# A change to a kernel

A Trainium2 kernel in raw Bass. Each change is traced through the code before it is run; then its result is given, and at the end why.

## The inputs

From the reference program:

~~~python
D_MODEL = 2048
BATCH = 1
SEQ = 256
DEPTH = 1
CTX_LEN = 256
GRID_W = 64
GLA_HEADS = 4
GLA_V_WIDTH = D_MODEL // 2
GLA_K_WIDTH = GLA_V_WIDTH // 2
GLA_HEAD_K = GLA_K_WIDTH // GLA_HEADS
GLA_HEAD_V = GLA_V_WIDTH // GLA_HEADS
GLA_GATE_RANK = 16
GLA_GATE_TEMP = 16.0
GLA_CHUNK = 64
HY_WIDTH = D_MODEL // 2
HY_EMB_DIM = 33
HY_FILTER_HIDDEN = 64
HY_N_INNER = 2
HY_FAST_DECAY = 0.3
HY_SLOW_DECAY = 1.5
HY_DECAY_TARGET = 1e-2
FFN_HIDDEN = ((8 * D_MODEL // 3 + 255) // 256) * 256
NORM_EPS = 1e-6
IN_SIZES = (GLA_K_WIDTH, GLA_K_WIDTH, GLA_V_WIDTH, GLA_GATE_RANK, GLA_GATE_RANK,
            GLA_V_WIDTH, 3 * HY_WIDTH, 2 * D_MODEL)
IN_WIDTH = sum(IN_SIZES)
IN_OFFSETS = tuple(sum(IN_SIZES[:i + 1]) for i in range(len(IN_SIZES) - 1))
CTX_COL_START = IN_SIZES[0]
CTX_COL_END = sum(IN_SIZES[:5])
kernel_name = "hybrid_gla_hyena_dit_layer"
~~~

The reference program's inputs, by name, type and shape:

~~~text
x: float32 [1, 256, 2048]
c: float32 [1, 2048]
ctx: float32 [1, 256, 2048]
c_ctx: float32 [2048]
w_ada: float32 [1, 2048, 12288]
b_ada: float32 [1, 12288]
norm_pre_mix: float32 [1, 2048]
norm_post_mix: float32 [1, 2048]
norm_pre_ffn: float32 [1, 2048]
norm_post_ffn: float32 [1, 2048]
w_in: float32 [1, 2048, 10272]
gla_wg_f: float32 [1, 16, 512]
gla_bg_f: float32 [1, 512]
gla_wg_b: float32 [1, 16, 512]
gla_bg_b: float32 [1, 512]
gla_norm: float32 [1, 256]
hy_short_w: float32 [1, 3, 3072]
hy_short_b: float32 [1, 3072]
hy_emb_w: float32 [1, 33, 64]
hy_emb_b: float32 [1, 64]
hy_mlp_w: float32 [1, 2, 64, 64]
hy_mlp_b: float32 [1, 2, 64]
hy_freq: float32 [1, 3, 64]
hy_out_w: float32 [1, 64, 2048]
hy_skip: float32 [1, 1024]
p_gla: float32 [1, 1024, 2048]
p_hy: float32 [1, 1024, 2048]
w_out: float32 [1, 2048, 2048]
ffn_gate: float32 [1, 2048, 5632]
ffn_up: float32 [1, 2048, 5632]
ffn_down: float32 [1, 5632, 2048]
~~~

## The kernel

This version passes the check below. Parts that the changes do not touch are left out, as marked.

~~~python
import math
from contextlib import ExitStack
import numpy as np
import concourse.bass as bass
from concourse import mybir
D, SEQ, CTX = 2048, 256, 256
HEADS, DK, DV, RANK = 4, 128, 256, 16
KW_, VW_ = HEADS * DK, HEADS * DV
CHUNK, TEMP = 64, 16.0
HY, EMB, HID = 1024, 33, 64
FFN = 5632
EPS = 1e-6
P = 128
# ... lines 14 to 18 left out
K_ID, K_ONE, K_TRI, K_TRC, K_REL, K_FWD = 0, 128, 256, 640, 896, 1408
K_SEL = K_FWD + 512
K_END = K_SEL + 32
def layer(nc, x, c, ctxt, c_ctx, w_ada, b_ada, n_pre_mix, n_post_mix, n_pre_ffn, n_post_ffn, w_in,
# ... lines 23 to 27 left out
    MUL, ADD, SUB = ALU.mult, ALU.add, ALU.subtract
    es = ExitStack()
    with es:
        def sem(name):
            return es.enter_context(nc.semaphore(name))
        KB = 1024
        O_RAW, O_HI, O_A2, O_ACC, O_GB = 0, 32 * KB, 48 * KB, 56 * KB, 64 * KB
        O_HX, O_RC, O_M, O_C = 72 * KB, 104 * KB, 136 * KB, 192 * KB
        O_COL = O_C + K_END * 4
# ... lines 37 to 42 left out
        def at(name, off, shape, dt=f32):
            return nc.alloc_sbuf_tensor_at(name, shape, dt, offset=BASE + off)
# ... lines 45 to 48 left out
        hi_w = at("hi_w", O_RC + 16 * KB, [P, 4, 1024], f32r)
        hi_end = at("hi_end", O_M + 16 * KB, [P, 2, 1024], f32r)
        a2raw = at("a2raw", O_A2, [P, 2, 1024])
        acc = at("acc", O_ACC, [P, D])
        grow = at("grow", O_GB, [P, D])
        hxc = at("hxc", O_HX, [P, 2, KD, 512], f32r)
        hx, hc = hxc[:, 0], hxc[:, 1]
        ada_raw = [at(f"ada_raw{i}", O_M + o * KB, [P, 4, 512]) for i, o in enumerate((0, 8, 48))]
# ... lines 57 to 60 left out
        filt_f = at("filt_f", O_RC + 8 * KB, [P, HY])
        filt_b = at("filt_b", O_RC + 12 * KB, [P, HY])
        kk = at("kk", O_RC + 16 * KB, [P, 2, 2, HY])
        toks = at("toks", O_M + 16 * KB, [P, 4, D])
        outw = at("outw", O_RC + 24 * KB, [P, HY])
# ... lines 66 to 71 left out
        junk = at("junk", O_GB, [P, D])
        junkc = at("junkc", O_HX + 16 * KB, [P, D])
# ... lines 74 to 80 left out
        kk2 = at("kk2", O_M, [P, 2, 2, HY])
        kl = at("kl", O_M + 16 * KB, [P, 2, KW_])
        vl = at("vl", O_M + 20 * KB, [P, 2, VW_])
        kc = at("kc", O_M + 28 * KB, [P, 2, KW_])
        lr = at("lr", O_M + 32 * KB, [P, 512])
        qt = at("qt", O_M + 36 * KB, [P, HEADS, SEQ])
        vc = at("vc", O_M + 40 * KB, [P, 2, VW_])
        g = at("g", O_M + 40 * KB, [P, 8, SEQ])
        lac = at("lac", O_M + 48 * KB, [P, 2, 1024])
        otok = at("otok", O_M + 48 * KB, [P, 2, HEADS, DV])
        ot = at("ot", O_M + 48 * KB, [P, 8, SEQ])
        so = at("so", O_COL + 1664, [P, 2, 2, HEADS])
        modq = at("modq", O_COL + 1664, [P, 2, 4])
        la = at("la", O_RC, [P, 2, 1024])
        s0 = at("s0", O_RC + 8 * KB, [P, 8, DV])
        ks = at("ks", O_RC + 16 * KB, [P, 2, 2, KW_])
        kt = at("kt", O_RC + 24 * KB, [P, HEADS, SEQ])
        osq = at("osq", O_RC + 28 * KB, [P, 2, DV])
        t_a = at("t_a", O_M, [P, 2, 1024])
        t_b = at("t_b", O_M + 8 * KB, [P, 2, 1024])
        ex = at("ex", O_M, [P, 2, 2, 2, P])
        qq = at("qq", O_M + 4 * KB, [P, 2, 2, 2, P])
        sn = at("sn", O_M + 8 * KB, [P, 2, 3, DV])
        sm = at("sm", O_M + 14 * KB, [P, 2, 2, P])
# ... lines 105 to 108 left out
        u_ = at("u", O_M + 28 * KB, [P, 8, SEQ])
        x0 = at("x0", O_M + 20 * KB, [P, 8, SEQ])
        ut = at("ut", O_RC + 16 * KB, [P, 2, HY])
        yhy = at("yhy", O_M + 40 * KB, [P, 8, SEQ])
        inv = at("inv", O_M + 16 * KB, [P, 2, SEQ])
        tf = at("tf", O_GB, [P, 4, 512])
        ab = at("ab", O_RC + 24 * KB, [P, 2, 2, 512])
        kb = at("kb", O_RC + 12 * KB, [P, 2, 512])
        mg = at("mg", O_RC, [P, 32, SEQ])
        ohl = at("ohl", O_M, [P, 8, 512], f32r)
        yhl = at("yhl", O_M + 20 * KB, [P, 8, 512], f32r)
        mer = at("mer", O_HX, [P, KD, 512], f32r)
        evh = at("evh", O_M + 36 * KB, [P, 2, SEQ])
        pa = at("pa", O_M + 38 * KB, [P, 2, SEQ])
        pb = at("pb", O_M + 40 * KB, [P, 2, SEQ])
        evc = at("evc", O_EVC, [P, 2, SEQ])
        x1 = at("x1", O_RC, [P, 2, D])
        xn = at("xn", O_M, [P, 2, D])
# ... lines 127 to 132 stand in the diff
        yo = at("yo", O_HX, [P, 2, D])
        junk2 = at("junk2", O_M, [P, 2, D])
        cp = at("cp", O_C, [P, K_END])
        col1 = at("col1", O_COL, [P, P])
# ... lines 137 to 141 left out
        st = at("st", O_COL + 1472, [P, 40])
        eps = at("eps", O_COL + 1632, [P, 1])
        ident = cp[:, K_ID:K_ID + P]
        ones = cp[:, K_ONE:K_ONE + P]
# ... lines 146 to 154 left out
        def bank(b, n=1):
            return ps[:, 512 * b:512 * (b + n)]
        def halves(b, part):
            return bank(b, 2).rearrange("p (t h n) -> p t h n", t=2, h=2)[:, :, part, :]
        kk_dram = nc.dram_tensor("kk_dram", [P, 4 * HY], f32, kind="Internal").ap()
        s_emb, s_fwd = sem("s_emb"), sem("s_fwd")
        s_vec = sem("s_vec")
        s_zero = sem("s_zero")
        s_x, s_ctx = sem("s_x"), [sem(f"s_ctx{i}") for i in range(2)]
        s_rms, s_norm = sem("s_rms"), sem("s_norm")
        s_lrw, s_tri = sem("s_lrw"), sem("s_tri")
        s_win = sem("s_win")
        ada_in = [sem(f"ada_in{i}") for i in range(3)]
        ada_mm, ada_rows = sem("ada_mm"), sem("ada_rows")
        ada_cols, ada_mod = sem("ada_cols"), sem("ada_mod")
        turned, evt_done, hx_done = sem("turned"), sem("evt_done"), sem("hx_done")
        flt_pe, flt_dve = sem("flt_pe"), sem("flt_dve")
        spec_pe, spec_act = sem("spec_pe"), sem("spec_act")
        kv_pe, kv_ev, kv_ev0 = sem("kv_pe"), sem("kv_ev"), sem("kv_ev0")
        s_id, s_vec0, s_vec1 = sem("s_id"), sem("s_vec0"), sem("s_vec1")
        t_sem = {e: sem(f"start_{e}") for e in "pda"}
        kvw_in = [sem(f"kvw_in{i}") for i in range(5)]
        w_in_s = [sem(f"w_in{i}") for i in range(RING)]
        hi_done, lo_done, mm_done = sem("hi_done"), sem("lo_done"), sem("mm_done")
        ev_act, ev_dve, gate_done = sem("ev_act"), sem("ev_dve"), sem("gate_done")
        x_sem = {e: sem(f"step_{e}") for e in "pda"}
        a2_in = [sem(f"a2_in{i}") for i in range(2)]
        a2_done = sem("a2_done")
        s_wgz, s_kks, s_kkl, s_inv = sem("s_wgz"), sem("s_kks"), [sem(f"s_kkl{i}") for i in range(2)], sem("s_inv")
        s_row = [sem(f"s_row{i}") for i in range(4)]
# ... lines 185 to 197 stand in the diff
        c_act, c_dve, c_pe = sem("c_act"), sem("c_dve"), sem("c_pe")
        NKV = 24
        GROUPS = ([("q", i, 4) for i in range(2)] + [("g", i, 4) for i in range(4)]
                  + [("zh", i, 4) for i in (4, 5, 6, 7, 8, 9, 10, 11, 0, 1, 2, 3)]
# ... lines 202 to 261 left out
        RESULTS = [(0, 0, 1024), (0, 1024, D), (1, 0, 1024), (1, 1024, 1536), (1, 1536, D)]
# ... lines 263 to 273 left out
        START = [("turn", 0, "pda"), ("turn", 1, "pd")]
# ... lines 275 to 315 left out
        def _(sp):
            sp.dma_start(toks[:, 0:2, :], x.rearrange("(t p) n -> p t n", p=P)).then_inc(s_x, 16)
            ada = w_ada[:, 0:2 * D].rearrange("(k p) (c n) -> p k c n", p=P, c=2)
            def ada_load(n):
                if n >= 3:
                    sp.wait_ge(ada_mm, n - 2)
                for c_ in range(2):
                    sp.dma_start(ada_raw[n % 3][:, :, 256 * c_:256 * (c_ + 1)],
                                 ada[:, 4 * (n % 4):4 * (n % 4) + 4, c_,
                                     256 * (n // 4):256 * (n // 4 + 1)]).then_inc(ada_in[n % 3], 16)
            def weight_load(uu):
                if NKV + 5 <= uu < NKV + RING:
                    sp.wait_ge(a2_done, 32)
                    sp.wait_ge(ada_cols, NB + 1)
                elif NKV <= uu < NKV + 5:
                    unit_done(sp, max(u for u in range(NKV) if slot_of(u) == uu - NKV))
                elif uu >= NKV + RING:
                    unit_done(sp, uu - RING)
                elif uu >= 5:
                    unit_done(sp, uu - 5)
                srcw, kt_n = unit_source(uu)
                dst = raw[:, slot_of(uu), :].rearrange("p (k n) -> p k n", k=kt_n)
                sp.dma_start(dst, srcw).then_inc(arrival(uu)[0], 16)
# ... lines 339 to 343 left out
            sp.dma_start(toks[:, 2, :], ctxt[0:P, :]).then_inc(s_ctx[0], 16)
            weight_load(2)
            sp.dma_start(toks[:, 3, :], ctxt[P:2 * P, :]).then_inc(s_ctx[1], 16)
            for b in range(NB - 1):
# ... lines 348 to 352 left out
                if b == 0:
                    for half in range(2):
                        sp.dma_start(outw[HID * half:HID * (half + 1), :],
                                     out_w[:, HY * half:HY * (half + 1)]).then_inc(s_win, 16)
                    sp.dma_start(win[:], k_win.rearrange("(t p) n -> p t n", p=P)
                                 ).then_inc(s_win, 16)
                weight_load(3 * b + 5)
                if b == 1:
                    sp.dma_start(lrw[:], w_in.rearrange("(k p) n -> p k n", p=P)
# ... lines 362 to 366 left out
            with sp.Fori(0, NG // 2) as it:
                for j in range(16):
                    w3 = (gate3, up3)[j // 4 % 2]
                    sp.wait_ge(mm_done, it * 16 + (NM + j - RING + 1))
                    sp.dma_start(raw[:, (NM + j) % RING, :].rearrange("p (k n) -> p k n", k=4),
# ... lines 372 to 374 left out
            with sp.Fori(0, FFN // P // 4) as it:
                for j in range(8):
                    sp.wait_ge(mm_done, it * 8 + (NM + NF + j - RING + 1))
                    sp.dma_start(raw[:, (NM + NF + j) % RING, :],
                                 w_down[bass.ds(it * 512 + P * (j // 2), P),
# ... lines 380 to 386 stand in the diff
        def _(pool):
            for v, r0, nr in ((b_ada[:, 0:2 * D], 32, 32), (b_ada[:, 3 * D:5 * D], 64, 32),
                              (n_pre_mix, 96, 16), (n_pre_ffn, 112, 16)):
                pool.dma_start(vrow1[r0:r0 + nr, :], v.rearrange("a (r n) -> (a r) n", n=P)
                               ).then_inc(s_vec0, 16)
            ada = w_ada.rearrange("(k p) n -> p k n", p=P)
            def a2_load(a):
                if a >= 2:
                    pool.wait_ge(a2_done, a - 1)
                r = a % 32
                if a < 32:
                    c0, k, dst = 3 * D + 1024 * (a // 16), a % 16, a2k[:, a % 2, :]
                else:
                    c0, k, dst = D * A2_CHUNK[a // 32] + 1024 * (r % 2), r // 2, a2raw[:, a % 2, :]
# ... lines 401 to 437 left out
            pool.dma_start(grow[:], b_ada[:, 2 * D:3 * D].broadcast_to([P, D])).then_inc(s_row[0], 16)
# ... lines 439 to 441 left out
            pool.dma_start(acc[:], n_post_mix.broadcast_to([P, D])).then_inc(s_row[1], 16)
# ... lines 443 to 445 left out
            pool.dma_start(x1[:], x.rearrange("(t p) n -> p t n", p=P)).then_inc(s_x1, 16)
            for a in range(84, 96):
                a2_load(a)
            pool.wait_ge(j_dve, 5)
            pool.dma_start(grow[:], b_ada[:, 5 * D:6 * D].broadcast_to([P, D])).then_inc(s_row[2], 16)
            for a in range(96, 128):
# ... lines 452 to 457 stand in the diff
            def link(ins):
                mine[0] += 1
                ins.then_inc(c_act, 1)
                act.wait_ge(c_act, mine[0])
# ... lines 462 to 464 left out
            for c0, c1 in ((K_ID, K_ONE + P), (K_SEL, K_END)):
                act.dma_start(cp[:, c0:c1], k_pack[:, c0:c1]).then_inc(s_id, 16)
# ... lines 467 to 480 left out
            def start_step(name, i=0):
                enter_step(act, "a", START, t_sem, startno(name, i))
                done = t_sem["a"]
                if name == "turn":
# ... lines 485 to 487 left out
                else:
                    rows_ = slice(0, P if i else HID)
                    nc.scalar.activation(hdn[rows_, i % 2, :], hdt[rows_, 3, :], ACT.Sin
                                         ).then_inc(done, 1)
            def square(t):
# ... lines 493 to 496 left out
                link(nc.scalar.activation((junk if t < 2 else junkc)[:], toks[:, t, :], ACT.Square,
                                          accum_out=st[:, t:t + 1]))
            def rms(s_):
                nc.scalar.activation(st[:, 4 + 2 * s_:6 + 2 * s_], st[:, 2 * s_:2 * s_ + 2], ACT.Sqrt,
                                     bias=eps[:, 0:1], scale=1.0 / D).then_inc(s_rms, 1)
            def ready(func):
                nc.scalar.activation(st[:, 39:40], eps[:, 0:1], func)
            def kv_copy(idx):
                g_, s_, t = piece(0, idx)
                act.wait_ge(kv_pe, idx + 1)
                nc.scalar.activation(kvp[:, 11 - (4 * g_ + 2 * s_ + t), :], bank(idx % 4), ACT.Copy
                                     ).then_inc(kv_ev0, 1)
            def cut_high(uu):
# ... lines 510 to 514 left out
                nc.scalar.activation(high_of(uu), raw[:, slot_of(uu), :], ACT.Copy
                                     ).then_inc(hi_done, 1)
            def rows(b):
# ... lines 518 to 520 left out
                nc.scalar.activation(modrow[:], bank(6), ACT.Copy).then_inc(ada_rows, 1)
# ... lines 522 to 604 left out
            def evac(n):
# ... lines 606 to 608 left out
                if kind == "w":
                    for t in (1, 0):
                        if t == 0:
                            act.wait_ge(j_dve, 2 * i + 1)
# ... lines 613 to 616 left out
                else:
# ... lines 618 to 621 left out
                    nc.scalar.activation(evc[:], halves(b, 1), ACT.Copy).then_inc(ev_act, 1)
# ... lines 623 to 627 left out
            def step(n):
# ... lines 629 to 632 left out
                if name == "lrsum":
                    act.wait_ge(kv_pe, 12 * (NB - 1) + LR_LAST + 2)
                    nc.scalar.activation(lrq[:], bank(7), ACT.Copy).then_inc(done, 1)
# ... lines 636 to 675 left out
            for uu in range(NKV + 3, NM):
# ... lines 677 to 682 left out
                if done in (77, 78):
                    if done == 77:
                        act.wait_ge(ev_dve, N_GRP["g"][-1] + 1)
                    part = g[:, 4 * (done - 77):4 * (done - 77) + 4]
                    nc.scalar.activation(part, part, ACT.Silu).then_inc(g_silu, 1)
# ... lines 688 to 690 left out
            def w_square(t, half, accum):
                return nc.scalar.activation(xn[:, t, 1024 * half:1024 * (half + 1)],
                                            bank(4 * half + 2 * t, 2), ACT.Square,
                                            accum_out=st[:, accum:accum + 1])
            def quarter(t, c0, accum):
                b = 4 * (c0 // 1024) + 2 * t + c0 // 512 % 2
                return nc.scalar.activation(xn[:, t, c0:c0 + 512], bank(b), ACT.Square,
                                            accum_out=st[:, accum:accum + 1])
            def x_square(t, c0, c1, accum):
                return nc.scalar.activation(xn[:, t, c0:c1], x1[:, t, c0:c1], ACT.Square,
                                            accum_out=st[:, accum:accum + 1])
            def root(dst, src, part):
                return nc.scalar.activation(st[:, dst:dst + 1], st[:, src:src + 1], ACT.Sqrt,
                                            bias=part, scale=1.0 / D)
            nc.scalar.activation(st[:, 38:39], eps[:, 0:1], ACT.Sqrt)
            cut_high(NM)
            cut_high(NM + 1)
            act.wait_ge(j_dve, 3)
            link(w_square(0, 1, 14))
            act.wait_ge(j_sum, 1)
            root(18, 14, st[:, 16:17]).then_inc(j_act, 1)
# ... lines 712 to 714 left out
            link(x_square(0, 0, D, 22))
            root(24, 22, eps[:, 0:1]).then_inc(j_act, 1)
# ... lines 717 to 720 left out
            root(19, 38, st[:, 17:18]).then_inc(j_act, 1)
            act.wait_ge(j_x, 2)
            x_square(1, 0, 1024, 23).then_inc(j_act, 1)
            act.wait_ge(j_x, 3)
            x_square(1, 1024, 1536, 36).then_inc(j_act, 1)
            act.wait_ge(j_x, 4)
            link(x_square(1, 1536, D, 39))
            act.wait_ge(j_sum, 4)
            root(25, 39, st[:, 37:38]).then_inc(j_act, 1)
            for j in range(KD):
                act.wait_ge(n_pe, j + 1)
# ... lines 732 to 740 left out
            def high_at(base_u, j, slot, it=None, per=16):
# ... lines 742 to 746 left out
                nc.scalar.activation(hi[:, slot, :], raw[:, uu % RING, :], ACT.Copy
                                     ).then_inc(hi_done, 1)
            def gate_up(it, j):
                high_at(NM, j, j % 4, it)
                if j in (10, 18):
# ... lines 752 to 754 left out
                    nc.scalar.activation(ft[:, 0].rearrange("p (t n) -> p t n", t=2),
                                         halves(4 * k, 1), ACT.Copy)
                    nc.scalar.activation(ft[:, 1].rearrange("p (t n) -> p t n", t=2),
                                         halves(4 * k + 2, 1), ACT.Copy).then_inc(f_act, 1)
# ... lines 759 to 765 left out
            def hidden_high(kt_i, slot, it=None):
                if kt_i >= 4:
                    if it is None:
                        act.wait_ge(mm_done, NM + NF + 2 * (kt_i - 3))
                    else:
                        act.wait_ge(mm_done, it * 8 + (NM + NF + 2 * (kt_i - 3)))
                src = hf[:, kt_i, :] if it is None else \
                    hf[:, bass.ds(it * 4 + kt_i, 1), :].rearrange("p a n -> p (a n)")
# ... lines 774 to 779 stand in the diff
                if j % 2 == 0:
                    hidden_high(j // 2, j // 2)
                high_at(NM + NF, j, j % 4)
            with act.Fori(0, (FFN // P - 4) // 4 - 1) as it:
                for j in range(8, 16):
# ... lines 785 to 787 left out
            for kt_i in range(KF - 4, KF):
                hidden_high(kt_i, kt_i % 4)
                for half in range(2):
# ... lines 791 to 796 left out
                    nc.scalar.activation(end_high(kt_i, half), raw[:, uu % RING, :], ACT.Copy
                                         ).then_inc(hi_done, 1)
            nc.scalar.activation(st[:, 19:20], eps[:, 0:1], ACT.Sqrt)
            def y_square(b, width, accum):
                nc.scalar.activation(junk2[:, b // 4, 512 * (b % 4):512 * (b % 4) + 512 * width],
                                     bank(b, width), ACT.Square, accum_out=st[:, accum:accum + 1]
# ... lines 803 to 805 left out
            act.wait_ge(y_row, 1)
            y_square(0, 2, 28)
            act.wait_ge(y_sum, 1)
            nc.scalar.activation(st[:, 34:35], st[:, 32:33], ACT.Sqrt, bias=eps[:, 0:1], scale=1.0 / D
                                 ).then_inc(e_act, 1)
# ... lines 811 to 818 left out
            nc.scalar.activation(st[:, 35:36], st[:, 36:37], ACT.Sqrt, bias=st[:, 33:34], scale=1.0 / D
                                 ).then_inc(e_act, 1)
        @block.vector
        def _(dve):
            mine = [0]
            V = nc.vector
            def link(ins):
                mine[0] += 1
                ins.then_inc(c_dve, 1)
                dve.wait_ge(c_dve, mine[0])
# ... lines 829 to 831 left out
            def start_step(name, i=0):
                enter_step(dve, "d", START, t_sem, startno(name, i))
                done = t_sem["d"]
                if name == "turn":
# ... lines 836 to 864 left out
            def filter_pair(m):
                i, cols = m // 2, slice(512 * (m % 2), 512 * (m % 2 + 1))
# ... lines 867 to 876 left out
            def a2(a):
# ... lines 878 to 892 left out
                if k == 0:
                    V.tensor_scalar(dst, src, cs[:, 0, 0:1], None, MUL).then_inc(a2_done, 1)
                else:
                    dve.wait_ge(a2_done, a if a < 32 else a - 1)
                    V.scalar_tensor_tensor(dst, src, cs[:, 0, k:k + 1], dst, MUL, ADD
                                           ).then_inc(a2_done, 1)
# ... lines 899 to 921 left out
            def first_features(k, s_):
# ... lines 923 to 927 left out
                V.tensor_tensor(low, src, high.bitcast(f32), SUB).then_inc(hx_done, 1)
            def features(b, s_):
                for q in range(2):
# ... lines 931 to 935 left out
                    V.tensor_tensor(low, src, high.bitcast(f32), SUB).then_inc(hx_done, 1)
            def kv_evac(b, idx):
                p = 12 * b + idx
                g_, s_, t = piece(b, idx)
                part = kvp[:, 11 - idx, :]
# ... lines 941 to 949 left out
                V.tensor_tensor(dst, bank(idx % 4), part, ADD).then_inc(kv_ev, 1)
            def cut_low(uu):
                V.tensor_tensor(lo[:, slot_of(uu), :], raw[:, slot_of(uu), :],
                                high_of(uu).bitcast(f32), SUB).then_inc(lo_done, 1)
# ... lines 954 to 999 left out
            def evac(n):
# ... lines 1001 to 1012 left out
                elif kind == "zh":
                    link(V.tensor_tensor(evc[:], halves(b, 0), evc[:], ADD))
                    part, tile0 = i // 4, 2 * (i % 4)
# ... lines 1016 to 1045 left out
            def gated(i, t):
                V.tensor_tensor(yt[:, t, 1024 * i:1024 * (i + 1)], bank(4 * i + 2 * t, 2),
                                grow[:, 1024 * i:1024 * (i + 1)], MUL).then_inc(j_dve, 1)
# ... lines 1049 to 1054 left out
            def step(n):
# ... lines 1056 to 1067 left out
                elif name == "row":
                    dve.wait_ge(s_row[1], 16)
                    V.tensor_tensor(grow[:], grow[:], acc[:], MUL).then_inc(done, 1)
# ... lines 1071 to 1120 left out
                elif name == "oturn":
                    dve.wait_ge(g_silu, 2)
# ... lines 1123 to 1130 left out
                elif name == "dft":
# ... lines 1132 to 1134 left out
                    for ri in range(2):
                        ins = V.tensor_tensor(ab[:, 1, ri], bank(ri), ab[:, 1, ri], SUB)
                    ins.then_inc(done, 1)
                elif name == "ksum":
                    dve.wait_ge(s_kkl[i], 16)
                    dve.wait_ge(done, upto(STEPS, "d", n - 1))
                    half = slice(512 * i, 512 * (i + 1))
                    for ri in range(2):
                        ins = V.tensor_tensor(kb[:, ri], kk2[:, 0, ri, half], kk2[:, 1, ri, half], SUB)
# ... lines 1144 to 1148 left out
                elif name in ("prod_a", "prod_b"):
                    dve.wait_ge(done, upto(STEPS, "d", n - 1))
                    n_, half = int(name == "prod_b"), slice(512 * i, 512 * (i + 1))
# ... lines 1152 to 1156 left out
                    V.tensor_tensor(kr, tf[:, 0], tf[:, 1], SUB)
                    V.tensor_tensor(ki, tf[:, 2], tf[:, 3], ADD).then_inc(done, 1)
                elif name == "gsum":
                    dve.wait_ge(done, upto(STEPS, "d", n - 1))
                    half = slice(512 * i, 512 * (i + 1))
                    for ri in range(2):
                        ins = V.tensor_tensor(kk2[:, 1, ri, half], kk2[:, 0, ri, half], kb[:, ri], SUB)
# ... lines 1164 to 1179 left out
                elif name == "cut":
                    src, dst = ((ot, ohl), (yhy, yhl))[i]
                    link(V.tensor_copy(dst[:, :, 0:256], src[:]))
                    V.tensor_tensor(dst[:, :, 256:512], src[:], dst[:, :, 0:256].bitcast(f32), SUB
# ... lines 1184 to 1197 left out
            def gain(t, c0, c1):
                return V.scalar_tensor_tensor(x1[:, t, c0:c1], yt[:, t, c0:c1], st[:, 20 + t:21 + t],
                                              x1[:, t, c0:c1], MUL, ADD)
            def gated_quarter(c0):
                V.tensor_tensor(yt[:, 1, c0:c0 + 512], bank(6 + c0 // 512 % 2), grow[:, c0:c0 + 512],
                                MUL).then_inc(j_dve, 1)
            def add_part(dst, src, part):
                return V.tensor_scalar(st[:, dst:dst + 1], st[:, src:src + 1], 1.0 / D, part, MUL, ADD)
# ... lines 1206 to 1211 stand in the diff
            gated(1, 0)
            unit_low(NM)
            dve.wait_ge(j_act, 1)
            link(V.reciprocal(st[:, 20:21], st[:, 18:19]))
            dve.wait_ge(s_x1, 16)
            dve.wait_ge(j_dve, 3)
            gain(0, 0, 1024)
            gain(0, 1024, D).then_inc(j_x, 1)
            dve.wait_ge(w_sq, 2)
            add_part(17, 15, st[:, 17:18]).then_inc(j_sum, 1)
            gated_quarter(1024)
            unit_low(NM + 1)
# ... lines 1224 to 1230 stand in the diff
            link(V.reciprocal(st[:, 21:22], st[:, 19:20]))
            dve.wait_ge(j_dve, 4)
            gain(1, 0, 1024).then_inc(j_x, 1)
            gain(1, 1024, 1536).then_inc(j_x, 1)
            dve.wait_ge(j_dve, 5)
            gain(1, 1536, D).then_inc(j_x, 1)
# ... lines 1237 to 1240 left out
            dve.wait_ge(j_act, 4)
            add_part(37, 23, EPS).then_inc(j_sum, 1)
            dve.wait_ge(j_act, 5)
            dve.wait_ge(j_sum, 3)
# ... lines 1245 to 1252 stand in the diff
                pair, e = slice(2 * m, 2 * m + 2), evt2[:, 2 * (m % 2):2 * (m % 2) + 2, :]
                link(V.tensor_copy(hx2[:, pair, 0:256], e))
                V.tensor_tensor(hx2[:, pair, 256:512], e, hx2[:, pair, 0:256].bitcast(f32), SUB
                                ).then_inc(n_dve, 1)
                if m in (3, 5):
                    unit_low(NM + 1 + m // 2)
            def low_at(uu, it=None, per=16):
                dve.wait_ge(hi_done, (uu + 1) if it is None else it * per + (uu + 1))
                V.tensor_tensor(lo[:, uu % RING, :], raw[:, uu % RING, :],
                                hi[:, uu % 4, :].bitcast(f32), SUB).then_inc(lo_done, 1)
# ... lines 1263 to 1290 left out
            def hidden_low(kt_i, slot, it=None):
                dve.wait_ge(hs_hi, (kt_i + 1) if it is None else it * 4 + (kt_i + 1))
                src = hf[:, kt_i, :] if it is None else \
                    hf[:, bass.ds(it * 4 + kt_i, 1), :].rearrange("p a n -> p (a n)")
                V.tensor_tensor(hs[:, slot, 256:512], src, hs[:, slot, 0:256].bitcast(f32), SUB
# ... lines 1296 to 1301 stand in the diff
                    V.tensor_tensor(grow[:], bank(0, 4), grow[:], ADD).then_inc(s_grow, 1)
                if j in (15, 16):
                    hidden_low(j - 15, j - 15)
            for j in range(4, 8):
# ... lines 1306 to 1313 left out
            for kt_i in range(KF - 4, KF):
                hidden_low(kt_i, kt_i % 4)
                for half in range(2):
                    uu = NM + NF + 2 * kt_i + half
                    dve.wait_ge(hi_done, uu + 1)
                    V.tensor_tensor(lo[:, uu % RING, :], raw[:, uu % RING, :],
                                    end_high(kt_i, half).bitcast(f32), SUB).then_inc(lo_done, 1)
            def scaled_row(b, width):
                t, cols = b // 4, slice(512 * (b % 4), 512 * (b % 4) + 512 * width)
                V.tensor_tensor(yo[:, t, cols], bank(b, width), grow[:, cols], MUL
                                ).then_inc(y_row, 1)
            def result(n):
                t, c0, c1 = RESULTS[n]
                V.scalar_tensor_tensor(yo[:, t, c0:c1], yo[:, t, c0:c1], st[:, 12 + t:13 + t],
                                       x1[:, t, c0:c1], MUL, ADD).then_inc(e_dve, 1)
            dve.wait_ge(s_row[3], 16)
            dve.wait_ge(s_grow, 1)
            link(V.tensor_tensor(grow[:], grow[:], acc[:], MUL))
# ... lines 1332 to 1336 left out
            V.tensor_tensor(st[:, 32:33], st[:, 28:29], st[:, 29:30], ADD).then_inc(y_sum, 1)
            dve.wait_ge(e_act, 1)
            V.reciprocal(st[:, 12:13], st[:, 34:35]).then_inc(y_inv, 1)
            dve.wait_ge(y_inv, 1)
            dve.wait_ge(y_row, 2)
# ... lines 1342 to 1345 left out
            dve.wait_ge(y_sq, 4)
            link(V.tensor_tensor(st[:, 33:34], st[:, 30:31], st[:, 31:32], ADD))
            V.tensor_scalar(st[:, 33:34], st[:, 33:34], 1.0 / D, EPS, MUL, ADD).then_inc(y_sum, 1)
            scaled_row(6, 1)
# ... lines 1350 to 1358 stand in the diff
            mm, turn = nc.tensor.matmul, nc.tensor.transpose
            def start_step(name, i=0):
                enter_step(pe, "p", START, t_sem, startno(name, i))
                done = t_sem["p"]
                if name == "turn" and i == 0:
# ... lines 1364 to 1366 left out
                    turn(bank(4)[:, 0:P], vrow1[:], ident).then_inc(done, 1)
                elif name == "turn":
                    pe.wait_ge(s_vec, 16 * 10)
                    turn(bank(5)[:, 0:112], vrow2[:], ident[0:112, 0:112]).then_inc(done, 1)
                elif name == "sine":
                    pe.wait_ge(s_emb, 64)
                    if i == 0:
                        ins = mm(bank(7)[0:HID, 0:256], embw[:], ztile[:], start=True, stop=True)
                    else:
                        ins = mm(bank(7)[:, 0:256], mlpw[:, i - 1].rearrange("p a n -> p (a n)"),
                                 hdn[0:HID, i - 1, :], start=True, stop=True)
                    ins.then_inc(done, 1)
            def filter_pair(m):
# ... lines 1380 to 1386 left out
                for half, b in ((0, 7), (1, 5)):
                    rows_ = slice(HID * half, HID * (half + 1))
                    ins = mm(bank(b), hdn[rows_, 0, i:SEQ:2], outw[rows_, c0:c0 + 512],
                             start=True, stop=True)
                ins.then_inc(flt_pe, 1)
            def spectrum(m):
# ... lines 1393 to 1399 left out
                ins = mm(bank(7), fwd[:, i, k, :], src[:, i, 512 * half:512 * (half + 1)], start=True,
                         stop=True)
                ins.then_inc(spec_pe, 1)
            def ada_unit(n):
# ... lines 1404 to 1406 left out
                for q in range(4):
                    ins = mm(bank(6)[32 * q:32 * q + 32, :], csp[:, 4 * (n % 4) + q, :],
# ... lines 1409 to 1411 left out
            def shift_sums(pieces):
                pe.wait_ge(a2_done, pieces)
                for j in range(8):
                    ins = mm(bank(6)[:, 16 + j:17 + j], acck[:, P * j:P * (j + 1)], ones[:, 0:1],
                             start=True, stop=True)
                return ins
            def columns(b):
                pe.wait_ge(ada_rows, b + 1)
                for r in range(4):
                    ins = turn(bank(6)[:, P * r:P * (r + 1)], modrow[:, P * r:P * (r + 1)], ident)
# ... lines 1422 to 1424 left out
            def keep_running(n):
                for _ in range(n):
                    mm(bank(1)[:, 0:P], ident, ident, start=True, stop=True)
            def turn_tokens(k, tiles=range(4)):
# ... lines 1429 to 1433 left out
                else:
                    pe.wait_ge(s_norm, 1 + tiles[0] // 2)
                    if tiles[0]:
                        pe.wait_ge(evt_done, k + 1)
                for t in tiles:
                    ins = turn(bank(4 + k % 2)[:, P * t:P * (t + 1)], toks[:, t, P * k:P * (k + 1)],
# ... lines 1440 to 1512 left out
            def step(n):
# ... lines 1514 to 1522 left out
                elif name == "red":
                    pe.wait_ge(a2_done, 64)
# ... lines 1525 to 1533 left out
                elif name == "ctxw":
                    pe.wait_ge(s_tri, 16)
                    for d in range(2):
                        for t in range(2):
                            far = 1 - t if (t == 0) == (d == 0) else None
                            cols = slice(512 * d, 512 * (d + 1))
# ... lines 1540 to 1563 left out
                elif name == "cum":
                    for d in range(2):
                        for t in range(2):
                            for half in range(2):
                                rows = slice(64 * half, 64 * half + 64)
                                part = rel[d].rearrange("p (v n) -> p v n", v=2)[rows, :, rows]
# ... lines 1570 to 1628 left out
            def column_sums():
                for j in range(KD):
                    ins = mm(bank(0)[:, j:j + 1], acc[:, P * j:P * (j + 1)], ones[:, 0:1],
                             start=True, stop=True)
                return ins
            start_step("turn", 0)
            start_step("turn", 1)
# ... lines 1636 to 1695 left out
            pe.wait_ge(a2_done, 96)
            pe.wait_ge(ev_act, N_GRP["w"][0] + 1)
            pe.wait_ge(j_dve, 2)
            column_sums().then_inc(j_cols, 1)
            def ffn_unit(j, it=None, first=False):
# ... lines 1701 to 1704 left out
                for kq in range(4):
                    if it is None and j < 4 and kq % 2 == 0:
                        pe.wait_ge(n_dve, 2 * q + kq // 2 + 1)
                    high_products(4 * k + 2 * up, NM + j, kq, hx2, 4 * q + kq, q == kq == 0,
                                  high_of(NM + j) if first else None)
# ... lines 1710 to 1727 stand in the diff
                ffn_unit(j)
            pe.wait_ge(n_act, KD)
            for j in range(8, 16):
                ffn_unit(j)
            with pe.Fori(0, NG // 2 - 2) as it:
                for j in range(16):
                    ffn_unit(j, it)
# ... lines 1735 to 1744 stand in the diff
                    off = 0 if it is None else it
                    pe.wait_ge(hs_lo, (kt_i + 1) if it is None else it * 4 + (kt_i + 1))
                    for half in range(2):
                        uu = NM + NF + 2 * kt_i + half
# ... lines 1749 to 1771 left out
            def last_products(t, half, quarters=range(2)):
                for s in quarters:
                    b, cols = 4 * t + 2 * half + s, slice(512 * s, 512 * s + 512)
                    for kt_i in range(KF - 3, KF):
# ... lines 1776 to 1778 left out
                        h_, l_ = (hs[:, kt_i % 4, 256 * part + P * t:256 * part + P * (t + 1)]
                                  for part in range(2))
                        w_h = end_high(kt_i, half)[:, cols]
                        w_l = lo[:, (NM + NF + 2 * kt_i + half) % RING, cols]
                        mm(bank(b), h_, w_h, start=False, stop=False)
                        mm(bank(b), h_, w_l, start=False, stop=False)
                        ins = mm(bank(b), l_, w_h, start=False, stop=kt_i == KF - 1)
# ... lines 1786 to 1792 left out
def constants():
# ... lines 1794 to 1820 left out
    tt = np.concatenate([step, np.ones(1, f)])[:, None]
# ... lines 1822 to 1863 left out
~~~

## The check

Each version is built for the chip and then run in the instruction-level simulator with its race detector on. The run must end, and the outputs must be finite and agree with the reference within bounds. A version can fail by a data race, a semaphore race, a deadlock, NaN or inf, wrong values, a read of memory that it has not written, or a refusal by the build. The simulator fills memory that was never written with NaN and refuses most reads of bytes that still belong to an earlier tile.

## Change 1, to the kernel above

~~~diff
--- before.py
+++ after.py
@@ -127,6 +127,8 @@
         yt = at("yt", O_M + 16 * KB, [P, 2, D])
         evt2 = at("evt2", O_M + 36 * KB, [P, 4, SEQ])
         hx2 = at("hx2", O_HX, [P, KD, 512], f32r)
+        acc_h = at("acc_h", O_RC + 24 * KB, [P, D], f32r)
+        acc_l = at("acc_l", O_ACC, [P, D], f32r)
         hf = at("hf", O_M, [P, FFN // P, SEQ])
         ft = at("ft", O_M + 44 * KB, [P, 4, 512])
         hs = at("hs", O_RC + 16 * KB, [P, 4, 512], f32r)
@@ -185,13 +187,14 @@
         s_x1 = sem("s_x1")
         j_act, j_dve, j_pe = sem("j_act"), sem("j_dve"), sem("j_pe")
         j_cols, j_mod, j_x, w_half = sem("j_cols"), sem("j_mod"), sem("j_x"), sem("w_half")
+        j_xn0 = sem("j_xn0")
         j_sum, j_xn, w_sq = sem("j_sum"), sem("j_xn"), sem("w_sq")
         n_pe, n_act, n_dve = sem("n_pe"), sem("n_act"), sem("n_dve")
         f_act, f_add, f_up = sem("f_act"), sem("f_add"), sem("f_up")
-        g_silu = sem("g_silu")
+        g_silu, s_hi, s_lo = sem("g_silu"), sem("s_hi"), sem("s_lo")
         f_silu, f_dve, s_grow = sem("f_silu"), sem("f_dve"), sem("s_grow")
         hs_hi, hs_lo = sem("hs_hi"), sem("hs_lo")
-        e_act, e_dve = sem("e_act"), sem("e_dve")
+        e_act, e_dve, e_pool = sem("e_act"), sem("e_dve"), sem("e_pool")
         y_done, y_inv = sem("y_done"), sem("y_inv")
         y_sq, y_row, y_sum = sem("y_sq"), sem("y_row"), sem("y_sum")
         s_out = sem("s_out")
@@ -380,7 +383,10 @@
                                         1024 * (j % 2):1024 * (j % 2) + 1024]
                                  ).then_inc(w_in_s[(NM + NF + j) % RING], 16)
             for n, (t, c0, c1) in enumerate(RESULTS):
-                sp.wait_ge(e_dve, n + 1)
+                if n == 4:
+                    sp.wait_ge(e_pool, 1)
+                else:
+                    sp.wait_ge(e_dve, n + 1)
                 sp.dma_start(out[P * t:P * (t + 1), c0:c1], yo[:, t, c0:c1]).then_inc(s_out, 16)
             sp.wait_ge(s_out, 16 * len(RESULTS))
         @block.gpsimd
@@ -452,6 +458,11 @@
                 a2_load(a)
             pool.wait_ge(j_pe, 1)
             pool.dma_start(acc[:], n_post_ffn.broadcast_to([P, D])).then_inc(s_row[3], 16)
+            pool.wait_ge(y_inv, 2)
+            pool.wait_ge(y_row, 5)
+            t, c0, c1 = RESULTS[4]
+            nc.gpsimd.scalar_tensor_tensor(yo[:, t, c0:c1], yo[:, t, c0:c1], st[:, 13:14],
+                                           x1[:, t, c0:c1], MUL, ADD).then_inc(e_pool, 1)
         @block.scalar
         def _(act):
             mine = [0]
@@ -774,6 +785,9 @@
                 nc.scalar.activation(hs[:, slot, 0:256], src, ACT.Copy).then_inc(hs_hi, 1)
             for j in range(4, 20):
                 gate_up(NG // 2 - 1, j)
+                if j == 4:
+                    act.wait_ge(a2_done, 128)
+                    nc.scalar.activation(acc_h[:], acc[:], ACT.Copy).then_inc(s_hi, 1)
                 if j in (13, 14):
                     hidden_high(j - 13, j - 13)
             for j in range(4, 8):
@@ -1206,6 +1220,9 @@
             def scaled(t, half):
                 cols = slice(1024 * half, 1024 * (half + 1))
                 return V.tensor_scalar(xn[:, t, cols], x1[:, t, cols], st[:, 26 + t:27 + t], None, MUL)
+            def scaled_part(part):
+                cols = slice(512 * part, 512 * (part + 1))
+                return V.tensor_scalar(xn[:, 1, cols], x1[:, 1, cols], st[:, 27:28], None, MUL)
             dve.wait_ge(ev_act, N_GRP["w"][0] + 1)
             V.tensor_scalar(st[:, 16:18], st[:, 12:14], 1.0 / D, EPS, MUL, ADD).then_inc(j_sum, 1)
             dve.wait_ge(w_half, 1)
@@ -1224,7 +1241,7 @@
             dve.wait_ge(j_act, 2)
             link(V.reciprocal(st[:, 26:27], st[:, 24:25]))
             scaled(0, 0).then_inc(f_dve, 1)
-            scaled(0, 1)
+            scaled(0, 1).then_inc(j_xn0, 1)
             dve.wait_ge(w_sq, 3)
             gated_quarter(1536)
             dve.wait_ge(j_act, 3)
@@ -1245,8 +1262,8 @@
             add_part(37, 36, st[:, 37:38]).then_inc(j_sum, 1)
             dve.wait_ge(j_act, 6)
             link(V.reciprocal(st[:, 27:28], st[:, 25:26]))
-            scaled(1, 0).then_inc(j_xn, 1)
-            scaled(1, 1).then_inc(j_xn, 1)
+            for part in range(4):
+                scaled_part(part).then_inc(j_xn, 1)
             dve.wait_ge(mm_done, NM)
             for m in range(KD // 2):
                 dve.wait_ge(n_act, 2 * m + 2)
@@ -1296,6 +1313,9 @@
                                 ).then_inc(hs_lo, 1)
             for j in range(4, 20):
                 gate_up(NG // 2 - 1, j)
+                if j == 6:
+                    dve.wait_ge(s_hi, 1)
+                    V.tensor_tensor(acc_l[:], acc[:], acc_h[:].bitcast(f32), SUB).then_inc(s_lo, 1)
                 if j == 14:
                     dve.wait_ge(j_pe, 1)
                     dve.wait_ge(s_row[2], 16)
@@ -1350,9 +1370,10 @@
             dve.wait_ge(y_sq, 5)
             scaled_row(7, 1)
             dve.wait_ge(e_act, 2)
-            link(V.reciprocal(st[:, 13:14], st[:, 35:36]))
+            V.reciprocal(st[:, 13:14], st[:, 35:36]).then_inc(y_inv, 1)
+            dve.wait_ge(y_inv, 2)
             dve.wait_ge(y_row, 5)
-            for n in (2, 3, 4):
+            for n in (2, 3):
                 result(n)
         @block.tensor
         def _(pe):
@@ -1710,18 +1731,22 @@
                     ins = low_products(4 * k + 2 * up, NM + j, kq, hx2, 4 * q + kq,
                                        4 * q + kq == KD - 1)
                 ins.then_inc(mm_done, 1)
+            def turn_xn(j, tiles):
+                for t in tiles:
+                    ins = turn(bank(4 + j % 4)[:, P * t:P * (t + 1)], xn[:, t, P * j:P * (j + 1)],
+                               ident)
+                return ins
+            pe.wait_ge(j_xn0, 1)
+            pe.wait_ge(j_dve, 5)
+            pe.wait_ge(j_act, 2)
+            for j in range(4):
+                turn_xn(j, (0,))
             for j in range(KD):
-                if j % 8 == 0:
-                    pe.wait_ge(j_xn, j // 8 + 1)
-                if j == 0:
-                    pe.wait_ge(j_dve, 5)
-                    pe.wait_ge(j_act, 2)
+                if j % 4 == 0:
+                    pe.wait_ge(j_xn, j // 4 + 1)
                 if j >= 4:
                     pe.wait_ge(n_act, j - 3)
-                for t in range(2):
-                    ins = turn(bank(4 + j % 4)[:, P * t:P * (t + 1)], xn[:, t, P * j:P * (j + 1)],
-                               ident)
-                ins.then_inc(n_pe, 1)
+                turn_xn(j, (1,) if j < 4 else (0, 1)).then_inc(n_pe, 1)
                 if j in (5, 9, 13):
                     ffn_unit(j // 4 - 1, first=True)
             for j in range(3, 8):
@@ -1735,10 +1760,12 @@
             for j in range(16):
                 ffn_unit(j, NG // 2 - 2)
                 if j == 11:
-                    pe.wait_ge(a2_done, 128)
+                    pe.wait_ge(s_lo, 1)
                     pe.wait_ge(f_up, NG - 1)
                     for q in range(4):
-                        ins = mm(bank(q), ones, acc[:, 512 * q:512 * (q + 1)], start=True, stop=True)
+                        cols = slice(512 * q, 512 * (q + 1))
+                        mm(bank(q), ones.bitcast(f32r), acc_h[:, cols], start=True, stop=False)
+                        ins = mm(bank(q), ones.bitcast(f32r), acc_l[:, cols], start=False, stop=True)
                     ins.then_inc(j_pe, 1)
             def down(kts, it=None):
                 for kt_i in kts:
~~~

### Trace

1. Hunks in order.
 - New names: `acc_h` (f32r, 8 KiB, `O_RC + 24 * KB`) and `acc_l` (f32r, at `O_ACC`, the bytes of `acc`).
 - New semaphores `j_xn0`, `s_hi`, `s_lo`, `e_pool`.
 - SP: the store of result 4 waits on `e_pool` 1 rather than `e_dve` 5.
 - Pool: after the last `acc` load, a `scalar_tensor_tensor` makes result 4 from `yo`, `st[:, 13:14]`, `x1`.
 - ACT: in the last gate/up round at j = 4, copies `acc` to `acc_h`.
 - DVE: `scaled_part` quarters, `j_xn0` on `scaled(0, 1)`, four `j_xn` increments instead of two, the `acc_l` subtraction at j = 6, `y_inv` in place of a link, results 2 and 3 only.
 - PE: tile 0 of `xn` is transposed early for j = 0..3 into banks 4..7; the column sum of `acc` becomes two f32r matmuls per bank 0..3.

2. Bytes of `acc_h`. `O_RC` is 104 KiB, so `acc_h` covers 128 to 136 KiB and ends at `O_M`. `x1` (16 KiB) covers 104 to 120, and `hs` covers 120 to 128. Neither overlaps. Slots 2 and 3 of `hi_w` do overlap, as do the earlier `outw`, `ab`, `kt` and `mg`. In the gate/up loops `high_at` writes `hi`, not `hi_w`; `high_of` is used only for the `first=True` units 0..2. By the last round those matmuls are far back: 160 units of `mm_done` have paced the ring since. `end_high` is left out; it writes after `hidden_high(kt_i, ...)`, whose printed wait `mm_done, NM + NF + 2 * (kt_i - 3)` lies past the column sum on the PE queue. No overlap in time is visible.

3. Does anybody overwrite `acc` under the split? The last writers are the DVE `a2` steps, through `a2_done` 128. ACT waits `a2_done` 128, reads `acc`, writes `acc_h`, raises `s_hi`. DVE waits `s_hi` 1, then computes `acc - acc_h` into `acc_l`, in place element for element: the same address and width, so there is no shifted overlap, and a `tensor_tensor` has no 2-port mode that would split the range. PE waits `s_lo` 1. That also covers `acc_h`, since `s_lo` follows `s_hi`. The Pool reload of `acc` waits `j_pe` 1, which the last of the eight matmuls raises. The DVE later reads `acc` behind `s_row[3]` 16. The chain is complete.

4. Can the new waits form a cycle? With NG = 22 (256 columns each), a round is 16 units and the last is round 10. ACT blocks after `gate_up(10, 4)` until `a2_done` 128. If DVE still had `a2` calls behind a `low_at` needing units 5 or later, that would hang. Lines 1263 to 1290, where those calls must lie, are left out. `a2(a)` takes a Python number in its waits. The printed tail loop holds no `a2` call outside `gate_up`, and DVE at j = 6 itself expects a finished `acc`. Downstream: DVE needs high part 6 before its j = 6 subtraction, and ACT gives it after j = 4. PE at j = 11 already needs low part 11, which lies behind DVE's j = 6. So the `s_lo` wait adds no backward edge. The Pool loads for 96..127 wait only on `j_dve` 5 and `a2_done`.

5. The sum itself. `ones.bitcast(f32r)` is 128 x 128 of 1.0, exact in any rounding. Each bank q gets `start=True, stop=False` with `acc_h`, then `start=False, stop=True` with `acc_l`. The first clears the bits of its bank and overwrites, the second adds, as the Trainium skill's PSUM page describes. Width is 512 fp32, one bank. The wait `f_up, NG - 1` frees banks 0..3 from group 20; group 21 has k = 1 and uses 4..7. High plus low restores `acc` to nearly fp32, and both operands are written as f32r. Whether a builder objects to a bitcast constant that no instruction wrote as f32r is not shown; the skill does not say.

6. Early transposes: are banks 4..7 free? DVE readers: `gated(1, 0)` reads banks 4 and 5 (`j_dve` 3), `gated_quarter(1024)` reads 6 (`j_dve` 4), `gated_quarter(1536)` reads 7 (`j_dve` 5). PE waits 5. ACT readers: `w_square(0, 1, 14)` reads 4 and 5 and is linked before `j_act` 1. The two `quarter` calls lie in left-out lines, but DVE passes `w_sq` 2 before `gated_quarter(1024)` and `w_sq` 3 before `gated_quarter(1536)`, so `j_dve` 5 implies whatever raised `w_sq` 3. A `quarter` of bank 7 is consistent with that: the accumulator 38 is used by `root(19, 38, ...)` next. No reader is left on printed evidence.

7. Is `xn[:, 0]` final? ACT used it as scratch in `w_square(0, 1)` and `x_square(0, 0, D)`, the latter linked before the `root(24, ...)` that gives `j_act` 2. DVE waits `j_act` 2 before `scaled(0, 0)` and `scaled(0, 1)`. The later ACT squares write `xn[:, 1]`. PE waits only on the second half's `j_xn0`; the first half is earlier on the same vector queue, which the Trainium skill's VectorE page has drained between ops, and `gain(0, 0, 1024)` before the `j_x` increment relies on the same order.

8. Main loop of the transposes by hand. j = 0: wait `j_xn` 1, tile 1 columns 0..127 into bank 4, columns 128..255, `n_pe` 1. j = 3: bank 7, still part 0 (columns 384..511). j = 4: wait `j_xn` 2 and `n_act` 1, both tiles into bank 4; part 1 covers columns 512..1023, that is j = 4..7. j = 12: `j_xn` 4, part 3. j = 15: columns 1920..2047, inside part 3. ACT reads bank 4 only after `n_pe` 1, when both tiles are in; PE is then in other banks until `n_act` allows reuse. A transpose with its own start flag clears bits, not data, so tile 0's numbers survive the tile 1 transpose. The fourth increment of `j_xn` matches the fourth wait.

9. Does `scaled_part` see the right operands? `st[:, 27:28]` is written by the linked reciprocal just before. ACT's last scratch write to `xn[:, 1]`, `x_square(1, 1536, D, 39)`, is linked before the root that raises `j_act` 6, which DVE waits for.

10. The tail. `y_inv` counts 1 for `st[:, 12]` and 2 for `st[:, 13]`, both by DVE in order, and DVE waits 1 before the second can be raised. `y_row` reaches 5 with `scaled_row(7, 1)`: row 0 gives 2, and row 1 gives widths 2, 1, 1. Pool waits both, so `yo[:, 1, 1536:2048]` and the scalar are ready; `x1` there was last written by `gain(1, 1536, D)`, seen by ACT through `j_x` 4 and back to DVE through `j_act` 6. All operands are SBUF, so the GpSimd ban on PSUM is met. Results 2 and 3 touch columns 0..1535, disjoint from result 4. SP takes `e_dve` 3 and 4 for n = 2 and 3, then `e_pool` 1. DVE raises `e_dve` exactly four times.

11. Legality of `scalar_tensor_tensor` on the Pool queue: the Trainium skill does not list that op for GpSimd, nor forbid it. This stays a residual risk for the build.

12. Weighing. No race, lost increment or stale operand appears on the printed lines. The riskiest new access is the early write of banks 4..7, closed by `pe.wait_ge(j_dve, 5)` behind `dve.wait_ge(w_sq, 3)`. Residual doubts are the unseen place of the last `a2` calls (a hang) and the two builder questions. The forecast is a pass.

Verdict before the run: it passes the check (chance of passing: 77 in 100).

### Result

The version was refused by the build.

~~~text
ValueError: I-1193: Engine Pool is invalid for TensorScalarPtr instruction. Must be DVE. A scalar_tensor_tensor runs only on the Vector engine (DVE), and the compiler refuses the program. Use nc.vector.scalar_tensor_tensor
  line 1888, in kernel: layer(nc, *args)
  line 392, in layer: @block.gpsimd
  line 464, in _: nc.gpsimd.scalar_tensor_tensor(yo[:, t, c0:c1], yo[:, t, c0:c1], st[:, 13:14],
~~~

## Trying a fix

Step 11 left this open: line 464 gives Pool a `scalar_tensor_tensor`, which the build allows only on DVE. The repair has DVE scale `yo` by `st[:, 13:14]`, raising `y_inv` to 3, and leaves Pool the two-tensor ADD with `x1`. Other printed calls already use `V`.

~~~diff
--- before.py
+++ after.py
@@ -459,9 +459,9 @@
             pool.wait_ge(j_pe, 1)
             pool.dma_start(acc[:], n_post_ffn.broadcast_to([P, D])).then_inc(s_row[3], 16)
-            pool.wait_ge(y_inv, 2)
+            pool.wait_ge(y_inv, 3)
             pool.wait_ge(y_row, 5)
             t, c0, c1 = RESULTS[4]
-            nc.gpsimd.scalar_tensor_tensor(yo[:, t, c0:c1], yo[:, t, c0:c1], st[:, 13:14],
-                                           x1[:, t, c0:c1], MUL, ADD).then_inc(e_pool, 1)
+            nc.gpsimd.tensor_tensor(yo[:, t, c0:c1], yo[:, t, c0:c1], x1[:, t, c0:c1], ADD
+                                    ).then_inc(e_pool, 1)
         @block.scalar
         def _(act):
@@ -1374,4 +1374,6 @@
             dve.wait_ge(y_inv, 2)
             dve.wait_ge(y_row, 5)
+            V.tensor_scalar(yo[:, 1, 1536:D], yo[:, 1, 1536:D], st[:, 13:14], None, MUL
+                            ).then_inc(y_inv, 1)
             for n in (2, 3):
                 result(n)
~~~

Pool now issues only a `tensor_tensor` on SBUF operands. DVE scales columns 1536 to 2047 after `y_inv` 2 and `y_row` 5; Pool adds `x1` at `y_inv` 3, and SP still stores at `e_pool` 1. Results 2 and 3 touch other columns. The main risk is a fault hidden so far: the tensor block is built later, and its `ones.bitcast(f32r)` may be refused because the constant was never written as f32r. Chance of passing: 72 in 100.

The patched version was refused by the build.

~~~text
DOES NOT COMPILE: [INTERNAL_ERROR] [NCC_INLA001] Unhandled exception with message: === BIR verification failed ===
Reason: Instruction output is consumed by FP32r matmult I-11073 but is not rounded to FP32r
Instruction: I-903
Opcode: DMACopy
Instruction Source: (DMACopy: I-903)Source Kernel "kernel:"File "kernel.py",line 410
Output index: 0
Argument AP:
Access Pattern: [[1952,128],[1,512]]
Offset: 1408
Memory Location: {cp_141}@SB<0,213120>(128x7808)#Internal DebugInfo: <cp_141||[128, 1952]>
~~~

### A second try, on top of the first

The engine fault is gone and one that it hid now shows, the doubt of step 5. Matmul I-11073 takes an f32r operand whose producer does not round. The named producer, DMACopy I-903 at line 410, writes 512 columns of `cp` from offset 1408, which is `K_FWD`. `ones` is columns 128 to 255, so the verifier likely judges all writers of the named tensor `cp`. Change 1's `ones.bitcast(f32r)` is the only printed f32r view of `cp`; `acc_h` and `acc_l` are written as f32r by ACT and DVE. The repair needs ones in an f32r tensor written by an engine. The 128 columns from `K_FWD` serve: `fwd` feeds only the mixer's transforms, likely finished long before the last FFN round. ACT writes them before `acc_h`, so `s_hi` and `s_lo` cover both.

~~~diff
--- before.py
+++ after.py
@@ -130,4 +130,5 @@
         acc_h = at("acc_h", O_RC + 24 * KB, [P, D], f32r)
         acc_l = at("acc_l", O_ACC, [P, D], f32r)
+        ones_r = at("ones_r", O_C + K_FWD * 4, [P, P], f32r)
         hf = at("hf", O_M, [P, FFN // P, SEQ])
         ft = at("ft", O_M + 44 * KB, [P, 4, 512])
@@ -788,4 +789,5 @@
                 if j == 4:
                     act.wait_ge(a2_done, 128)
+                    nc.scalar.activation(ones_r[:], ones, ACT.Copy)
                     nc.scalar.activation(acc_h[:], acc[:], ACT.Copy).then_inc(s_hi, 1)
                 if j in (13, 14):
@@ -1767,6 +1769,6 @@
                     for q in range(4):
                         cols = slice(512 * q, 512 * (q + 1))
-                        mm(bank(q), ones.bitcast(f32r), acc_h[:, cols], start=True, stop=False)
-                        ins = mm(bank(q), ones.bitcast(f32r), acc_l[:, cols], start=False, stop=True)
+                        mm(bank(q), ones_r[:], acc_h[:, cols], start=True, stop=False)
+                        ins = mm(bank(q), ones_r[:], acc_l[:, cols], start=False, stop=True)
                     ins.then_inc(j_pe, 1)
             def down(kts, it=None):
~~~

Both f32r matmuls now read tensors written only by ACT or DVE with f32r outputs, and 1.0 is exact. `ones_r` takes 512 bytes inside `cp`, so the space total is unchanged, and source and target columns are disjoint. The risks are a verifier that matches producers by address, which would also meet the DMA into `acc` under `acc_l`, and a late reader of `fwd` on a left-out line. Existing f32r tensors that share bytes with DMA targets make the first unlikely. Chance of passing: 84 in 100.

The patched version passed the check.

The run confirms both cures for the check: a Pool `tensor_tensor` is accepted, and both f32r matmuls read rounded operands; it was not run on a chip. It gives up part of the move to Pool, since DVE still scales result 4. The two verifier results fit a check by named tensor: the refusal named a DMA into other columns of `cp` than `ones`, and the pass let `ones_r` lie on that DMA's bytes. That the bytes of `fwd` are free rests on left-out lines, a guess that the pass supports. No other printed place needs mending.

## Why change 1 failed

Two rules decide the case, and both come from the messages. `scalar_tensor_tensor` runs only on the Vector engine. A DMA that loads a kernel input into a tensor that an f32r matmul consumes must round its output to f32r; a bitcast of the matmul's operand changes how the bytes are read and rounds nothing, even where the value is 1.0 and exact.

Before change 1, `result(n)` on `dve` made result 4 too, and the column sum was `mm(bank(q), ones, acc[:, 512 * q:512 * (q + 1)], start=True, stop=True)`, a plain f32 matmul that asks for no rounding.

On a chip. The build refuses this version, so no program exists and nothing reaches a chip.

The trace in hindsight. Step 11 reached the right line and left it open: "This stays a residual risk for the build". Step 5 likewise reached the second fault: "Whether a builder objects to a bitcast constant that no instruction wrote as f32r is not shown". Step 12 counted both as residual doubts beside a forecast of a pass. Both were faults, and the first refusal hid the second.

The printed code gave a warning for each. Every other printed `scalar_tensor_tensor`, in `a2`, `gain` and `result`, is issued through `V`, and every other printed Pool instruction is a DMA or a wait. Every other printed bitcast is to f32, as in `high.bitcast(f32)`; `ones.bitcast(f32r)` alone goes the other way, on a tensor that DMAs fill.

Step 7 rested partly on the drain between vector ops. The Trainium skill's VectorE page says that this drain is not a fence that makes data visible, so that reason was too weak, though the patched version kept those lines and passed.

The hang that step 4 left open over the unseen `a2` calls did not occur in the patched version.

To carry over. When a change moves a compute instruction to another engine's queue, check that this engine accepts that very instruction before checking waits and operands: `scalar_tensor_tensor` is refused anywhere but on the Vector engine. When a change turns a matmul into f32r, check how each operand's tensor is written: a DMA that loads a kernel input into it must write f32r output, and a bitcast of a constant that such a DMA loaded as f32 does not meet this.
